# A change to a kernel

A Trainium2 kernel in raw Bass. Each change is traced through the code before it is run; then its result is given, and at the end why.

## The inputs

From the reference program:

~~~python
D_MODEL = 1024
BATCH = 1
SEQ = 512
DEPTH = 1
MIX_WIDTH = D_MODEL
GMLP_WIDTH = MIX_WIDTH // 2
RWKV_WIDTH = MIX_WIDTH - GMLP_WIDTH
HEAD_DIM = 64
GMLP_HEADS = GMLP_WIDTH // HEAD_DIM
RWKV_HEADS = RWKV_WIDTH // HEAD_DIM
CHUNK = 128
DECAY_LORA = 32
ICLR_LORA = 32
GATE_LORA = 96
RWKV_PROJ = 3 * RWKV_WIDTH + DECAY_LORA + ICLR_LORA + GATE_LORA
IN_WIDTH = 2 * GMLP_WIDTH + RWKV_PROJ
N_GROUPS = 4
EXPERTS_PER_GROUP = 8
N_EXPERTS = N_GROUPS * EXPERTS_PER_GROUP
TOP_K = 2
EXPERT_HIDDEN = 512
MOE_BLOCK = 128
RMS_EPS = 1e-6
LN_EPS = 1e-5
GN_EPS = 64e-5
DEPTH_2 = 2
PLE_DIM = 256
N_EVEN = (DEPTH_2 + 1) // 2
N_ODD = DEPTH_2 // 2
SSD_HEADS = 16
SSD_HEAD_DIM = 64
SSD_INNER = SSD_HEADS * SSD_HEAD_DIM
SSD_GROUPS = 2
SSD_HPG = SSD_HEADS // SSD_GROUPS
SSD_STATE = 128
SSD_CONV = 4
SSD_CHUNK = 128
SSD_XBC = SSD_INNER + 2 * SSD_GROUPS * SSD_STATE
SC_DIM = 1024
SC_CONV = 3
MIX_IN = SSD_INNER + SSD_XBC + SSD_HEADS + 3 * SC_DIM
MIX_OUT = SSD_INNER + SC_DIM
def setup_inputs(seed=0):
    out = dict(first_inputs(seed))
    for name, value in second_inputs(seed + 1).items():
        if name != "x":
            out[name + "_2"] = value
    return out
def setup_inputs(seed=0):
    import zlib
    import numpy as np
    out = dict(_drawn_inputs(seed))
    spreads = {}
    factors = {'ada_b': 4.974,
     'norm1_g': 3.462,
     'gmlp_ln_w': 7.621,
     'gmlp_ln_b': 29.05,
     'gmlp_bs': 3.46,
     'rwkv_w2': 6.962,
     'rwkv_a0': 2.727,
     'rwkv_k_k': 26.138,
     'rwkv_k_a': 5.449,
     'rwkv_gn_w': 27.071,
     'rwkv_gn_b': 46.335,
     'norm2_g': 3.524,
     'router_group_b': 8.0,
     'router_expert_b': 22.628,
     'ssd_conv_b_2': 8.0,
     'ssd_d_2': 4.399,
     'ssd_norm_w_2': 29.595,
     'b_qkv_2': 8.0,
     'attn_sinks_2': 8.0,
     'b_o_2': 5.052,
     'b_ple_gate_2': 8.0}
    for name, (base, spread) in spreads.items():
        noise = np.random.default_rng([zlib.crc32(name.encode()), seed]).standard_normal(out[name].shape)
        drawn = base * np.exp(spread * noise) if base else spread * noise
        out[name] = jnp.asarray(drawn.astype(out[name].dtype))
    for name, factor in factors.items():
        out[name] = (out[name] * factor).astype(out[name].dtype)
    return out
~~~

## The kernel

This version passes the check below. Parts that the changes do not touch are left out, as marked.

~~~python
from contextlib import ExitStack
import numpy as np
import concourse.bass as bass
from concourse import mybir
ALU = mybir.AluOpType
ACT = mybir.ActivationFunctionType
AX = mybir.AxisListType
F32 = mybir.dt.float32
I32 = mybir.dt.int32
F32R = mybir.dt.float32r
P = 128
SEQ = 512
# ... lines 13 to 15 left out
HD = 64
# ... lines 17 to 19 left out
UNIT = 2048
N_EXP = 32
# ... lines 22 to 24 left out
PAIRS = N_EXP // 2
LOW_ROWS = 64
# ... lines 27 to 30 left out
MAX_OVER = 2 * SEQ // (LOW_ROWS + 1)
OVER_STEPS = -(-(SEQ - LOW_ROWS) // P)
SBUF_AT = 16512
# ... lines 34 to 41 left out
QUARTER = UNIT // 4
PLAIN_GU = 2
S_AT = 2 * UNIT
FAST_AT = 3 * UNIT
A_AT = ((4 * UNIT, 8 * UNIT - 6 * QUARTER), (FAST_AT, 8 * UNIT - 6 * QUARTER))
# ... lines 47 to 49 left out
Q_CHANNELS = np.array([h * HD + d for h in Q_HEADS for d in range(HD)])
def chan(v):
    v = np.asarray(v).reshape(-1)
    n = -(-v.size // P)
    out = np.zeros((n * P,), v.dtype)
    out[: v.size] = v
    return out.reshape(n, P).T
def every(v):
    v = np.asarray(v).reshape(-1)
    return np.broadcast_to(v, (P, v.size))
def rows(w, k0, nk, cols):
    w = np.asarray(w)[k0 * P:(k0 + nk) * P][:, cols]
    return w.reshape(nk, P, -1).transpose(1, 0, 2)
def quarters(first, second, columns):
    return np.stack([rows(w, k0, 4, columns) for w, k0 in ((second, 0), (second, 4), (first, 0), (first, 4))], 1)
# ... lines 65 to 74 left out
] + [
    ("conv_w", 48, lambda a: np.concatenate([chan(a["ssd_conv_w_2"][0][t]) for t in range(4)], 1)),
    ("conv_b", 12, lambda a: chan(a["ssd_conv_b_2"][0])),
    ("sc_w", 24, lambda a: np.concatenate([chan(a["sc_conv_w_2"][0][t]) for t in range(3)], 1)),
    ("d_skip", 8, lambda a: chan(np.repeat(np.asarray(a["ssd_d_2"][0]), HD))),
# ... lines 80 to 83 left out
    ("b_q", 8, lambda a: chan(np.asarray(a["b_qkv_2"][0])[Q_CHANNELS])),
    ("b_k", 2, lambda a: chan(a["b_qkv_2"][0][1024:1280])),
    ("b_o", 8, lambda a: chan(a["b_o_2"][0])), ("b_ple", 16, lambda a: chan(a["b_ple_gate_2"])),
    ("router_w", 288, lambda a: np.concatenate(
        [rows(a["router_group_w"][0], 0, 8, slice(None)), rows(a["router_expert_w"][0], 0, 8, slice(None))], 2)),
    ("router_b", 36, lambda a: every(np.concatenate([a["router_group_b"][0], a["router_expert_b"][0]]))),
    ("b_v", 256, lambda a: every(a["b_qkv_2"][0][1280:1536])),
    ("sinks", 16, lambda a: every(np.asarray(a["attn_sinks_2"][0])[Q_HEADS])),
# ... lines 92 to 99 left out
def gm1(a):
    ws = np.asarray(a["gmlp_ws"][0]).transpose(2, 0, 1).reshape(P, 1024)
    return np.concatenate([ws, every(a["gmlp_ln_w"][0]), every(a["gmlp_ln_b"][0])], 1)
def gm2(a):
    out = np.zeros((P, 4, 512), np.float32)
    bs = np.asarray(a["gmlp_bs"][0])
# ... lines 106 to 108 left out
    out[0:32, 1] = np.asarray(a["rwkv_w2"][0])
    out[32:64, 1] = np.asarray(a["rwkv_a2"][0])
    out[:, 2] = every(a["rwkv_gn_w"][0])
    out[0:96, 3] = np.asarray(a["rwkv_g2"][0])
    return out.reshape(P, UNIT)
def moe_units(a):
# ... lines 115 to 122 stand in the diff
        plan.append((group, nk, nc, fill))
    def mat(group, key, layer, columns, k0=0, nk=KT):
        n = len(range(*columns.indices(1 << 20))) if isinstance(columns, slice) else len(columns)
        unit(group, nk, n, lambda a: rows(a[key][layer], k0, nk, columns))
# ... lines 127 to 144 left out
    for j in range(8):
        mat(("sc_ch", j), "w_in_mix_2", 0,
            np.r_[3600 + P * j:3728 + P * j, 4624 + P * j:4752 + P * j])
# ... lines 148 to 156 left out
    def ffn(layer):
        for half in range(2):
            for j in GATE_TILES[half]:
                if j < PLAIN_GU:
                    unit(("gu", layer, j), KT, 256, lambda a, j=j: np.concatenate(
                        [rows(a["w_ffn_gate_2"][layer], 0, 8, cols(P * j, P * j + P)),
                         rows(a["w_ffn_up_2"][layer], 0, 8, cols(P * j, P * j + P))], 2))
                else:
                    unit(("gu", layer, j), KT, 256, lambda a, j=j: quarters(
                        a["w_ffn_gate_2"][layer], a["w_ffn_up_2"][layer], cols(P * j, P * j + P)))
            for j in range(4):
                for k0, nk in HALF_UNITS[half]:
                    mat(("down", layer, half, j), "w_ffn_down_2", layer, cols(256 * j, 256 * j + 256), k0, nk)
# ... lines 170 to 177 left out
    for j in range(4):
        unit(("wo", j), KT, 256, lambda a, j=j: rows(
            np.asarray(a["w_o_2"][0])[Q_CHANNELS], 0, 8, cols(256 * j, 256 * j + 256)))
    ffn(1)
    return plan, n_first
PLAN, N_FIRST = dense_plan()
SPLIT_UNITS = [i for i, p in enumerate(PLAN) if p[0][0] not in ("ada",)]
SPLIT_NO = {i: n for n, i in enumerate(SPLIT_UNITS)}
UNITS_OF = {}
# ... lines 187 to 189 left out
FAST_NO = {u: i for i, u in enumerate(FAST)}
# ... lines 191 to 194 left out
def raw_plan():
    slot, use, before = ([None] * len(PLAN) for _ in range(3))
    last, uses = [None] * RAW, [0] * RAW
    for i, u in enumerate(LOAD_ORDER):
# ... lines 199 to 201 left out
        else:
            first_down = g[0] == "down" and g[2:] == (1, 0)
            ways = 2 if g[0] == "gu" or (g[0] == "down" and g[2] == 0) or first_down else\
                3 if g[0] in ("down", "ple_w") else 4
# ... lines 206 to 225 left out
LAST = PAIRS - 1
# ... lines 227 to 268 left out
        for which in ("mix", "ffn"):
# ... lines 270 to 302 left out
def build(nc, x_t, params, w_dense, p_t, w_moe, out_t, stop=None):
    ctx = ExitStack()
    with ctx:
        at_byte = [SBUF_AT]
# ... lines 307 to 319 left out
        gain = sb("gain", 64)
# ... lines 321 to 325 left out
        ident, ones, blk = (masks[:, P * i:P * i + P] for i in range(3))
# ... lines 327 to 333 left out
        def flat(lo, n):
            return arena[:, lo:lo + n]
        def area(lo, tiles):
            return arena[:, lo:lo + tiles * SEQ].rearrange("p (k t) -> p k t", k=tiles)
        X, H, SQA, YC = area(0, 8), area(4096, 8), area(8192, 8), area(22528, 8)
# ... lines 339 to 355 left out
        small = flat(sp + 4864, 512)
# ... lines 357 to 380 left out
        def parts_of(u, nk, nco):
            if u in FAST_NO:
                return fast_parts(A_AT[PLAN[u][0][1]][SPLIT_NO[u] % 2], 3 * QUARTER)
            if PLAN[u][0][0] == "down":
                return [v[:, 0:nk * nco].rearrange("p (k n) -> p k n", k=nk)
                        for v in fast_parts(A_AT[PLAN[u][0][1]][SPLIT_NO[u] % 2], 3 * QUARTER)]
            lo = 2 * (SPLIT_NO[u] % 2) * UNIT
            return [ring_r[:, lo + UNIT * i:lo + UNIT * i + nk * nco].rearrange("p (k n) -> p k n", k=nk)
                    for i in range(2)]
        def area_r(lo, tiles):
            if (lo, tiles) not in rounded:
                rounded[lo, tiles] = nc.alloc_sbuf_tensor_at(f"rounded{lo}_{tiles}", [P, tiles * SEQ], F32R,
                                                             offset=arena_at + 4 * lo)
# ... lines 394 to 396 left out
        class Ahead:
            def __init__(self, cut):
                self.cut, self.n, self.limit = cut, 0, N_FIRST - 1
# ... lines 400 to 407 left out
        def part_ready(eng, name, k):
            eng.wait_ge(sem("x_lo"), PART_NO[(name, k)] + 1)
        def part_hi_ready(eng, name, k):
            eng.wait_ge(sem("x_hi"), PART_NO[(name, k)] + 1)
        g1_at, g2_at = ((RAW + 2 * (SPLIT_NO[last_unit(g)] % 2)) * UNIT for g in (("zu", 1), ("zu", 0)))
        G1, G2 = ring[:, g1_at:g1_at + UNIT], ring[:, g2_at:g2_at + UNIT].rearrange("p (k n) -> p k n", k=4)
        LORAS = [(("lora_wa",), 64, 0), (("lora_g",), 96, 2)]
        VTMP = flat(sp, 2048)
        DECAY = -float(np.exp(-0.5))
# ... lines 417 to 421 left out
        MROW0, MROW = flat(sp, 2048), small
        H_P = parts(o + 3 * 2048, o + 5 * 2048, 8)
        CONV_P, GN_P = parts(14336, 4096, 4), parts(6144, 24576, 4)
        XI = flat(24576, 1024)
        XTS = [ring[:, g1_at + UNIT:g1_at + UNIT + 1024], flat(25600, 1024)]
        ABS = [t.rearrange("p (h t) -> p h t", h=8)
               for t in (ring[:, g1_at + UNIT + 1024:g1_at + 2 * UNIT], flat(18432, 1024))]
        AKS = [t.rearrange("p (h a t) -> p h a t", h=8, a=2)
               for t in (ring[:, g2_at + UNIT:g2_at + 2 * UNIT], flat(20480, 2048))]
# ... lines 431 to 453 left out
        FILLED_XT = [(0, 32, 32, 64), (64, 96, 96, P), (0, 64, 64, P)]
        SIDE, OVER = PAIRS, PAIRS + SIDE_SLOTS
        BLOCKS = OVER + MAX_OVER
# ... lines 457 to 463 stand in the diff
        side_i = ints[:, 88:88 + SIDE_SLOTS]
        side_in = ints[:, 92:92 + SIDE_SLOTS]
        order_i = ints[:, 96:96 + PAIRS]
# ... lines 467 to 489 left out
        ROW, BLK, EO = take_small(8), take_small(8), take_small(MAX_OVER + 1)
        DESC = take_small(8)
        EID, PAIR = take_small(32), take_small(8)
# ... lines 493 to 504 left out
        NONE = float(4 * SEQ)
# ... lines 506 to 511 left out
        OVER_LE = msmall[:, over_at:over_at + 32 * MAX_OVER].rearrange("p (b e) -> p b e", e=32)
        XG = [flat(MB + 6656 + 1024 * i, 1024) for i in range(2)]
        HB = [flat(21504 + 512 * i, 512) for i in range(2)]
        YS = [flat(12800, 1024), flat(13824, 512)]
# ... lines 516 to 520 left out
        def block_tile(b):
            n = BUFFER_OF[b]
            r = RING_BUFFER[n] if n < 4 else n
            t = ring[:, 2 * UNIT * r:2 * UNIT * (r + 1)] if n < 4 else flat((24576, 28672, 4096, 8192)[n - 4], 2 * UNIT)
            return t.rearrange("p (e n) -> p e n", e=2)
        def block_in(b):
            return sem(f"m_in{BUFFER_OF[b]}")
        def comb_bank(n):
            return bank(("comb", n)) if n < 4 else psD[:, (n - 4) // 2, (n - 4) % 2, :]
        def comb_at(k, m):
            return comb_bank(2 * m + k // 4)[:, P * (k % 4):P * (k % 4) + P]
        YG = [flat(4096 + 1024 * i, 1024) for i in range(4)] + [flat(28672 + 1024 * i, 1024) for i in range(4)]
        ZERO = YL = flat(17920, 1024)
        TOKEN = LAST_W = flat(20736, SEQ)
        DIAG = [flat(23296 + SEQ * c, SEQ) for c in range(2)]
        LAST_V = flat(33224, 2)
        SPREAD = flat(33232, P)
        w_rows = [psA[:, 1 + 2 * c, :] for c in range(2)]
        SQ3 = area(MB + 15360, 8)
        gate_bank, up_bank, y_banks = psD[:, 0, 0, :], psD[:, 0, 1, :], psD[:, 1, :, :]
        x_banks, h_bank = psA[:, 0:2, :], psA[:, 2, :]
        side_bank, y_side = psA[:, 2, :], psA[:, 3, :]
        XO, SG, HO = flat(16896, 1024), HB[0], flat(22528, 512)
# ... lines 544 to 565 left out
        def fill_target(name):
            what, p = name
            if what[0] == "x":
                return x_tiles(p % 2, what == "xs")
# ... lines 570 to 577 stand in the diff
            for n in range(4):
# ... lines 579 to 585 stand in the diff
                if l == 6:
                    token_rows_on_chip(sp_)
                if l == 7:
                    sp_.wait_ge(sem("rows_out"), 16 * 4)
                    filled_in(sp_, ("x", 0))
                if p > 0 and p not in pair_at:
                    sp_.wait_ge(sem("moe_consts"), 2)
# ... lines 593 to 601 stand in the diff
            n_over = sp_.value_load(over_i[0:1, MAX_OVER:MAX_OVER + 1], min_val=0, max_val=MAX_OVER)
# ... lines 603 to 613 stand in the diff
            sp_.wait_ge(sem("y_stored1"), 16 * SIDE_SLOTS)
            for m in range(4):
                for c in range(2):
                    sp_.dma_start(YG[4 * c + m], pair_rows[P * (4 * c + m):P * (4 * c + m + 1), :])\
                       .then_inc(sem(f"y_in{m}"), 16)
            load_dense(N_FIRST + 1)
            block_done(sp_, ("d", 1, LAST))
        def gather(pool, e, buf):
            return pool.indirect_dma_start(buf, None, token_rows,
                                           bass.IndirectOffsetOnAxis(ap=idx[:, e:e + 1], axis=0),
                                           bounds_check=SEQ - 1, oob_is_err=False)
        def gather_side(pool, p):
            return pool.indirect_dma_start(XG[1][0:64], None, token_rows,
                                           bass.IndirectOffsetOnAxis(ap=side_in[0:64, p:p + 1], axis=0),
                                           bounds_check=SEQ - 1, oob_is_err=False)
        side_rows = pair_rows.rearrange("r (h n) -> (r h) n", h=2)
        def scatter_side(pool, p):
            return pool.indirect_dma_start(side_rows, bass.IndirectOffsetOnAxis(ap=side_i[:, p:p + 1], axis=0),
                                           YS[1], None, bounds_check=4 * SEQ - 1, oob_is_err=False)
        def scatter(pool, e, buf):
            return pool.indirect_dma_start(pair_rows, bass.IndirectOffsetOnAxis(ap=pair_i[:, e:e + 1], axis=0),
# ... lines 635 to 643 left out
        def moe_pool(pool, step):
# ... lines 645 to 647 left out
            step(pool.iota(EID, [[1, 32]], base=0, channel_multiplier=0, allow_small_or_imprecise_dtypes=True))
            step(pool.iota(KEY0, [[-1, PAIRS]], base=PAIRS - 1, channel_multiplier=0,
                           allow_small_or_imprecise_dtypes=True))
            step(pool.memset(KEY0[:, 0:1], -float(4 * SEQ * PAIRS)))
            step(pool.memset(SLOT0, float(SIDE_AT[0])))
# ... lines 653 to 668 left out
            step(pool.tensor_tensor(PAIR_P, bc(SLOT, [P, PAIRS, PAIRS], 1), bc(EID[:, 0:PAIRS], [P, PAIRS, PAIRS], 2),
                                    ALU.subtract))
            step(pool.tensor_scalar(PAIR_P, PAIR_P, 0.0, None, ALU.is_equal))
            step(pool.tensor_tensor(PAIR_P, PAIR_P, bc(EID[:, 0:PAIRS], [P, PAIRS, PAIRS], 1), ALU.mult))
            half = PAIRS // 2
            while half:
                step(pool.tensor_tensor(PAIR_P[:, :, 0:half], PAIR_P[:, :, 0:half], PAIR_P[:, :, half:2 * half], ALU.add))
                half //= 2
# ... lines 677 to 714 left out
            n_over = pool.value_load(over_i[0:1, MAX_OVER:MAX_OVER + 1], min_val=0, max_val=MAX_OVER)
            with pool.If(n_over > 0):
                for b in range(MAX_OVER):
# ... lines 718 to 721 left out
        def moe_act(act, step, root, ahead, x_hi):
            for k in range(KT):
                act.wait_ge(sem("x_mixed"), k + 1)
                act.activation(SQA[:, k, :], X[:, k, :], ACT.Square).then_inc(sem("sq2"), 1)
            root(stat)
# ... lines 727 to 751 left out
            def y_copy(p):
# ... lines 753 to 757 left out
                dst = YL if p == LAST else YS[0]
                act.activation(dst.rearrange("p (h n) -> p h n", h=2), y_banks, ACT.Copy).then_inc(sem("y_copied"), 1)
            take_rows(("x", 0))
            for p in range(PAIRS):
# ... lines 762 to 766 left out
                    take_rows(("x", p + 1))
                if p > 0:
                    take_rows(("h", p - 1))
                    y_copy(p - 1)
# ... lines 771 to 777 stand in the diff
                with act.Fori(0, MAX_OVER) as b:
                    act.wait_ge(sem("o_pe"), b * 4 + 1)
                    act.activation(XO, x_banks, ACT.Copy).then_inc(sem("o_xe"), 1)
                    act.wait_ge(sem("o_pe"), b * 4 + 2)
# ... lines 782 to 790 left out
            ahead(N_FIRST)
            for m in range(1, 4):
                scale_rows(m)
            for m in range(4):
                for k in range(KT):
# ... lines 796 to 811 stand in the diff
            ready(dve, ("ss", 2))
            by_token(("ss", 2), PRE2)
            step(dve.tensor_scalar(stat, stat, 1.0 / D, 1e-6, ALU.mult, ALU.add))
            inv_sqrt(dve.nop(), stat)
# ... lines 816 to 818 left out
            for k in range(KT):
                dve.scalar_tensor_tensor(H[:, k, :], X[:, k, :], gain[:, k:k + 1], bank(sb2),
# ... lines 821 to 826 left out
            take(lgb, dve.tensor_copy(LGT[0:36], bank(lgb)[0:36]))
# ... lines 828 to 830 left out
            take(lgb, dve.tensor_tensor(LG, bank(lgb)[:, 0:144].rearrange("p (m e) -> p m e", m=4),
                                        bc(pc("router_b"), [P, 4, 36], 1), ALU.add))
            def top(values, top_v, diff, weight, onehot, n):
                step(dve.tensor_reduce(top_v, values, AX.X, ALU.max))
# ... lines 835 to 837 left out
                step(dve.tensor_reduce(T4, weight, AX.X, ALU.max))
# ... lines 839 to 843 left out
            step(dve.tensor_reduce(SEL, TMP, AX.X, ALU.add))
# ... lines 845 to 860 left out
            take(rk, dve.tensor_tensor(RK, BASE, inside, ALU.add))
            two = CNT.rearrange("p (q o) -> p q o", o=2)
            step(dve.tensor_tensor(KEY, two[:, :, 0], two[:, :, 1], ALU.max))
            step(dve.scalar_tensor_tensor(KEY, KEY, float(PAIRS), KEY0, ALU.mult, ALU.add))
            step(dve.tensor_tensor(PAIR_2, bc(KEY, [P, PAIRS, PAIRS], 1), bc(KEY, [P, PAIRS, PAIRS], 2), ALU.is_gt))
            step(dve.tensor_reduce(RANK, PAIR_2, AX.X, ALU.add))
            step(dve.tensor_scalar(SLOT, RANK, float(PAIRS - SIDE_AT[0]), -float(PAIRS - 1), ALU.is_ge, ALU.mult))
# ... lines 868 to 871 left out
            def places(column, row):
                for value, chosen in ((column, BLK), (row, ROW)):
                    step(dve.tensor_tensor(TB, OHAB, bc(value.rearrange("p m e -> p (m e)"), [P, 2, P], 1), ALU.mult))
                    step(dve.tensor_reduce(chosen, TB.rearrange("p c (m e) -> p (c m) e", m=4), AX.X, ALU.add))
# ... lines 876 to 882 left out
            step(dve.tensor_scalar(HIGH, RK, float(LOW_ROWS), float(LOW_ROWS), ALU.is_ge, ALU.mult))
# ... lines 884 to 886 left out
            step(dve.tensor_scalar(IN_FIRST, BLK, 0.0, float(P), ALU.is_gt, ALU.mult))
# ... lines 888 to 896 left out
            take(ix, dve.tensor_scalar(idv, bank(ix)[:, 0:PAIRS], NONE, None, ALU.add))
            step(dve.tensor_scalar(idt, idv, float(SEQ), -float(SEQ), ALU.is_ge, ALU.mult))
            dve.tensor_tensor(idx[:, 0:PAIRS], idt, idv, ALU.add).then_inc(sem("routed"), 1)
            dve.tensor_copy(pair_i[:, 0:PAIRS], idv)
            for c in range(2):
                dve.tensor_scalar(LAST_V[:, c:c + 1], idv[:, LAST:LAST + 1], -float(SEQ * c), None, ALU.add)
            step(dve.tensor_copy(RANK_E.rearrange("p (q o) -> p q o", o=2), bc(RANK, [P, PAIRS, 2], 2)))
            step(dve.tensor_scalar(MORE, RANK_E, float(SIDE_SLOTS), float(SIDE_ROWS), ALU.is_lt, ALU.mult))
            step(dve.scalar_tensor_tensor(LEFT, CNT, -float(LOW_ROWS), MORE, ALU.add, ALU.subtract))
            step(dve.tensor_scalar(OVB, LEFT, 0.0, None, ALU.is_gt))
            for n in range(1, OVER_STEPS):
                step(dve.scalar_tensor_tensor(OVB, LEFT, float(n * P), OVB, ALU.is_gt, ALU.add))
# ... lines 909 to 911 left out
            step(dve.tensor_scalar(BAS, BAS, float(OVER - 1 - SIDE), None, ALU.add))
            step(dve.tensor_scalar(HIGH, RK, float(LOW_ROWS), None, ALU.is_ge))
            step(dve.scalar_tensor_tensor(BASE, HIGH, -float(LOW_ROWS), bc(ROW0, [P, 4, 32], 1), ALU.mult, ALU.add))
            step(dve.tensor_scalar(MORE, MORE, float(LOW_ROWS), None, ALU.add))
            step(dve.tensor_tensor(OHS, RK, bc(MORE, [P, 4, 32], 1), ALU.subtract))
            step(dve.tensor_scalar(QQ, OHS, 0.0, None, ALU.is_ge))
            for n in range(1, OVER_STEPS):
                step(dve.scalar_tensor_tensor(QQ, OHS, float(n * P), QQ, ALU.is_ge, ALU.add))
            step(dve.tensor_tensor(TA, QQ, bc(BAS, [P, 4, 32], 1), ALU.add))
            step(dve.scalar_tensor_tensor(TA, QQ, 0.0, TA, ALU.is_gt, ALU.mult))
            step(dve.tensor_scalar(RANK_E, RANK_E, float(SIDE), None, ALU.add))
# ... lines 923 to 926 left out
            step(dve.scalar_tensor_tensor(OHS, QQ, -float(P), OHS, ALU.mult, ALU.add))
            step(dve.tensor_scalar(OHS, OHS, float(P), None, ALU.add))
# ... lines 929 to 933 left out
            step(dve.tensor_reduce(GS, GE, AX.X, ALU.add))
# ... lines 935 to 939 left out
            def late_places():
                dve.wait_ge(sem("late_idx"), 1)
                step(dve.tensor_scalar(LATE_V, side_bank[:, 0:LATE], NONE, None, ALU.add))
                step(dve.tensor_scalar(LATE_T, LATE_V, float(SEQ), -float(SEQ), ALU.is_ge, ALU.mult))
# ... lines 944 to 947 left out
                for q in range(4):
                    at_q = slice(32 * (q - q % 2), 32 * (q - q % 2) + 32)
                    step(dve.tensor_scalar(SIDE_V[32 * q:32 * q + 32], LATE_V[at_q, 0:SIDE_SLOTS], 2.0, float(q % 2),
                                           ALU.mult, ALU.add))
                dve.tensor_copy(side_i, SIDE_V).then_inc(sem("routed"), 1)
            def overflow_blocks():
                step(dve.tensor_tensor(OVER_LE, bc(INC, [P, MAX_OVER, 32], 1), bc(EID[:, 0:MAX_OVER], [P, MAX_OVER, 32], 2),
# ... lines 955 to 960 stand in the diff
                if p in SIDE_AT:
                    dve.wait_ge(sem("gu_done"), side_count(p))
                else:
# ... lines 964 to 981 left out
            def last_weights():
                dve.wait_ge(sem("moe_consts"), 3)
                dve.wait_ge(sem("last_w"), 3)
                for c in range(2):
                    step(dve.scalar_tensor_tensor(DIAG[c], TOKEN, LAST_V[:, c:c + 1], w_rows[c],
# ... lines 987 to 1006 left out
            n_over = dve.value_load(over_i[0:1, MAX_OVER:MAX_OVER + 1], min_val=0, max_val=MAX_OVER)
            with dve.If(n_over > 0):
                with dve.Fori(0, MAX_OVER) as b:
                    dve.wait_ge(sem("o_sg"), b + 1)
                    dve.tensor_tensor(HB[1], SG, up_bank, ALU.mult).then_inc(sem("o_h"), 1)
# ... lines 1012 to 1022 stand in the diff
                   .then_inc(sem("y_summed"), 1)
            sum_rows(0)
            ahead(N_FIRST)
            sum_rows(1)
            for m in range(4):
                if m in (1, 2):
                    sum_rows(m + 1)
                for k in range(KT):
                    dve.wait_ge(sem("combined"), 2 * m + k // 4 + 1)
# ... lines 1032 to 1041 stand in the diff
                if k < KT:
                    dve.scalar_tensor_tensor(X[:, k, :], X[:, k, :], pc("final_g", k), small[:, :],
                                             ALU.mult, ALU.mult).then_inc(sem("x_final"), 1)
                if k >= 1:
                    x_lo("x0", k - 1, X0_P, X[:, k - 1, :])
            ahead(N_FIRST + 1)
# ... lines 1048 to 1050 left out
        def moe_tensor(pe, aux, filled, dense, colsum, product, keep_clock, spread):
            out = aux(("ss", 2))
            for k, src in enumerate([PRE2, SQA[:, 6, :], SQA[:, 7, :]]):
                pe.wait_ge(sem("presum" if k == 0 else "sq2"), 1 if k == 0 else 6 + k)
                mm = pe.matmul(out, ones, src, start=(k == 0), stop=(k == 2))
# ... lines 1056 to 1079 left out
            filled(pe.matmul(out[:, P:2 * P], ones, sums, start=True, stop=True))
# ... lines 1081 to 1096 left out
            def down(tiles):
# ... lines 1098 to 1112 left out
            def fill(name):
                what, p = name
                if what[0] == "x":
                    pe.wait_ge(sem(f"xg_in{int(what == 'xs')}"), 16 * (p if what == "x" else sides_before(p) + 1))
                    src = XG[what == "xs"]
# ... lines 1118 to 1121 left out
                else:
                    pe.wait_ge(sem("h_done"), main_count(p) if what == "h" else side_count(p))
                    src = HB[what == "hs"]
# ... lines 1125 to 1127 left out
                for k in range(KT if what[0] == "x" else 4):
                    rows_ = src[0:P if what in ("x", "h") else 64, P * k:P * k + P]
# ... lines 1130 to 1140 left out
            def gate_up_block(j, p):
                b = ("gu", j, p)
                pe.wait_ge(block_in(b), 16 * BUFFER_USE[b])
# ... lines 1144 to 1172 left out
            def down_block(i, p):
                b = ("d", i, p)
                pe.wait_ge(block_in(b), 16 * BUFFER_USE[b])
# ... lines 1176 to 1242 left out
            with pe.If(n_over > 0):
                pe.wait_ge(sem("y_copied"), PAIRS)
                pe.wait_ge(sem("y_side_copied"), SIDE_SLOTS)
                with pe.Fori(0, MAX_OVER) as b:
# ... lines 1247 to 1250 left out
                    gate_up([over_tile(j) for j in range(4)]).then_inc(sem("o_pe"), 1)
# ... lines 1252 to 1261 left out
            def square_sum(m):
                blk_ = slice(P * m, P * m + P)
# ... lines 1264 to 1429 left out
        def second_act(act, step, root, ahead, x_hi):
# ... lines 1431 to 1443 left out
            act.activation(gain[0:16, 56:57], pc("a_log")[0:16], ACT.Exp).then_inc(sem("dt_exp"), 1)
# ... lines 1445 to 1451 left out
            for q in range(12):
# ... lines 1453 to 1456 left out
                dst = YS2[:, q, :] if q < 8 else BC[:, q - 8, :]
# ... lines 1458 to 1460 left out
                act.activation(dst, dst, ACT.Silu).then_inc(sem("xbc_done"), 1)
# ... lines 1462 to 1522 left out
            def layer_norm(n, root_done=lambda: None, part_done=lambda k: None):
                for k in range(KT):
                    act.wait_ge(sem("ln_c"), KT * n + k + 1)
                    act.activation(SQ2K[:, k, :], X[:, k, :], ACT.Square).then_inc(sem("ln_sq"), 1)
# ... lines 1527 to 1530 left out
                def add_bias(k):
                    part_ready(act, (("gu", "ple")[n % 2], layer), k)
                    act.activation(X[:, k, :], X[:, k, :], ACT.Identity, bias=bias[k]).then_inc(sem("ln_x"), 1)
# ... lines 1534 to 1694 left out
        def second_vector(dve, step, take, inv_sqrt, ahead, x_lo, by_token):
# ... lines 1696 to 1768 left out
            for q in range(12):
                g, b = ("xbc", q // 2), q % 2
                dst = YS2[:, q, :] if q < 8 else BC[:, q - 8, :]
# ... lines 1772 to 1845 left out
            def ys_lo(j):
                part_hi_ready(dve, "ys", j)
                dve.tensor_tensor(YS_LO[:, j, :], YS2[:, j, :], YS_HI[j], ALU.subtract)\
                   .then_inc(sem("x_lo"), 1)
# ... lines 1850 to 1873 left out
            def layer_norm(n):
# ... lines 1875 to 1889 left out
                for k in range(KT + 1):
# ... lines 1891 to 1893 left out
                    if k >= 1:
                        part_hi_ready(dve, (("gu", "ple")[n % 2], layer), k - 1)
                        dve.scalar_tensor_tensor(X_P[1][:, k - 1, :], X[:, k - 1, :],
                                                 pc(f"ln_{which}_b", 8 * layer + k - 1), X_P[0][:, k - 1, :],
                                                 ALU.add, ALU.subtract).then_inc(sem("x_lo"), 1)
# ... lines 1899 to 1920 left out
            for layer in range(2):
# ... lines 1922 to 1929 left out
                def input_sums():
# ... lines 1931 to 1939 left out
                    for i in range(4):
# ... lines 1941 to 1945 left out
                        dve.tensor_tensor(SUM_P[1][:, cs], SUMS[i], SUM_P[0][:, cs], ALU.subtract)\
                           .then_inc(sem("x_lo"), 1)
# ... lines 1948 to 1976 left out
                def hidden_lo(s):
# ... lines 1978 to 1980 left out
                    dve.tensor_tensor(lo_, CB[s % 2][:, 0:2, :], hi, ALU.subtract).then_inc(sem("x_lo"), 1)
# ... lines 1982 to 1988 left out
                def plain_lo(j):
                    part_hi_ready(dve, ("hid", layer), j)
                    dve.tensor_tensor(HID_P[1][:, j, :], TH[j], HID_P[0][:, j, :], ALU.subtract)\
                       .then_inc(sem("x_lo"), 1)
# ... lines 1993 to 2104 left out
        def second_tensor(pe, aux, filled, dense, colsum, weights, product, tile_of, spread_stat, keep_clock):
# ... lines 2106 to 2158 left out
            for j in range(8):
# ... lines 2160 to 2167 left out
                for o_ in range(2):
                    h = 2 * j + o_
                    for c in range(4):
                        cs = slice(P * c, P * c + P)
                        dst = out[HD * o_:HD * o_ + HD, cs]
# ... lines 2173 to 2374 left out
        def _(sp_):
            sp_.dma_start(XF, x_t).then_inc(sem("x_in"), 16)
            sp_.dma_start(par[:, :], params).then_inc(sem("par_in"), 16)
            def load(i):
                _, nk, nco, _ = PLAN[i]
                slot, before = RAW_SLOT[i], RAW_BEFORE[i]
                if before is not None:
# ... lines 2382 to 2390 left out
                    if slot == 3 and done:
                        sp_.wait_ge(sem("units_done"), last_unit(("down", layer_of(done[-1]), 1, 3)) + 1)
# ... lines 2393 to 2395 left out
            for i in LOAD_ORDER[:N_FIRST]:
# ... lines 2397 to 2402 left out
                if i == last_unit(("zu", 1)) + RAW:
                    for n, h in ((1, 0), (0, 1)):
                        at = g1_at if n == 0 else g2_at
                        sp_.wait_ge(sem("units_done"), last_unit(("zu", h)) + 1)
                        sp_.dma_start(ring[:, at:at + UNIT], w_dense[len(PLAN) + n]).then_inc(sem(f"gm{n + 1}_in"), 16)
# ... lines 2408 to 2418 left out
            step = Steps(pool, sem("pool_step"))
# ... lines 2420 to 2487 left out
        def _(act):
            step = Steps(act, sem("act_step"))
            roots = [0]
            def root(ap):
                roots[0] += 1
                act.wait_ge(sem("root_in"), roots[0])
                act.activation(ap, ap, ACT.Sqrt).then_inc(sem("root_out"), 1)
            def cut(n):
# ... lines 2496 to 2500 left out
                src = raw_quarters(FAST_NO[u], 1, 3) if u in FAST_NO else ring_of(u, nk, nco)
                act.activation(parts_of(u, nk, nco)[0], src, ACT.Copy).then_inc(sem("w_hi"), 1)
            ahead = Ahead(cut)
            ahead.limit = last_unit(("zu", 1))
            def x_hi(dst, src, **kw):
                act.activation(dst, src, ACT.Identity if kw else ACT.Copy, **kw).then_inc(sem("x_hi"), 1)
            act.wait_ge(sem("x_in"), 16)
            act.activation(SQAF[:, 0:2048], XF[:, 0:2048], ACT.Square).then_inc(sem("sq1"), 1)
            act.wait_ge(sem("pool_step"), 1)
# ... lines 2510 to 2527 left out
            def halves(name, h, buf, first):
                ahead.enter((name, h))
                group_ready(act, (name, h))
                for b in range(2):
                    n = first + 2 * h + b
                    act.activation(buf[:, 2 * h + b, :], dbank((name, h))[:, b, :], ACT.Identity,
                                   scale=gain[:, 8 + n:9 + n]).then_inc(sem("shift_a"), 1)
                if (name, h) != ("r", 0):
                    ahead.leave((name, h))
            def lora(g, w, i, n):
                ahead.enter(g)
                group_ready(act, g)
                act.activation(LO[0:w, i, :], dbank(g)[0:w, 0, :], ACT.Identity,
                               scale=gain[0:w, 8 + n:9 + n]).then_inc(sem("shift_a"), 1)
# ... lines 2542 to 2565 left out
            act.activation(gain[:, 32:48], gain[:, 48:64], ACT.Exp, scale=DECAY).then_inc(sem("chunk_gain"), 1)
# ... lines 2567 to 2605 left out
            def chain_copy(name, c, dst, src):
                chain_ready(act, name, c)
                act.activation(dst, src, ACT.Copy).then_inc(sem("chain_free"), 1)
# ... lines 2609 to 2663 left out
        def _(dve):
            step = Steps(dve, sem("dve_step"))
            asked = [0]
            def inv_sqrt(ins, ap):
                asked[0] += 1
                ins.then_inc(sem("root_in"), 1)
                dve.wait_ge(sem("root_out"), asked[0])
                step(dve.reciprocal(ap, ap))
            def ask_root():
                asked[0] += 1
                dve.nop().then_inc(sem("root_in"), 1)
                return asked[0]
            def inverse(count, ap):
                dve.wait_ge(sem("root_out"), count)
                step(dve.reciprocal(ap, ap))
            def take(name, ins):
                ins.then_inc(freed(name), 1)
                dve.wait_ge(freed(name), AUX_NO[name] // 4 + 1)
            def by_token(name, scratch):
# ... lines 2683 to 2686 left out
            def cut(n):
# ... lines 2688 to 2691 left out
                src = raw_quarters(FAST_NO[u], 1, 3) if u in FAST_NO else ring_of(u, nk, nco)
                dve.tensor_tensor(lo_, src, hi, ALU.subtract).then_inc(sem("w_lo"), 1)
            ahead = Ahead(cut)
            ahead.limit = last_unit(("zu", 1))
            def x_lo(name, k, both, src):
                part_hi_ready(dve, name, k)
                dve.tensor_tensor(both[1][:, k, :], src, both[0][:, k, :], ALU.subtract).then_inc(sem("x_lo"), 1)
# ... lines 2699 to 2711 left out
            def normed(tiles):
                for k in tiles:
                    ins = dve.tensor_tensor(H[:, k, :], X[:, k, :], small[:, :], ALU.mult)
# ... lines 2715 to 2781 left out
            half = small[:, 64:80]
# ... lines 2783 to 2898 left out
            def both(m):
# ... lines 2900 to 2920 left out
            def level_5(d):
                for q in range(2):
# ... lines 2923 to 2931 left out
                    take(n_, dve.tensor_tensor(XTS[d % 2][:, qs], XTS[d % 2][:, qs], bank(n_), ALU.add))
            def level_6(d):
                for q in range(2):
# ... lines 2935 to 2937 left out
                    take(n_, dve.tensor_tensor(XTS[d % 2][:, qs], XTS[d % 2][:, qs], bank(n_), ALU.add))
                    dve.nop().then_inc(sem("x_new"), 1)
            def new_state(c):
                chain_ready(dve, "st", c)
                fac = gain[:, 32:48].rearrange("p (j c) -> p j c", c=4)[:, :, c:c + 1].to_broadcast([P, 4, P])
# ... lines 2943 to 2952 left out
            def centred(c):
                n_ = ("gnm", c)
                ready(dve, n_)
                take(n_, dve.scalar_tensor_tensor(chunk(V, c), bank(n_).rearrange("p (j t) -> p j t", j=4), -1.0 / HD,
                                                  chunk(V, c), ALU.mult, ALU.add))
                dve.nop().then_inc(sem("gn_c"), 1)
            def variance(c):
# ... lines 2960 to 2962 left out
                take(n_, dve.tensor_scalar(chunk_norm(c), bank(n_)[rows_, 0:P], 1.0 / HD, 64e-5, ALU.mult, ALU.add))
                return ask_root()
            def scales(c, asked_at):
                inverse(asked_at, chunk_norm(c))
                dve.nop().then_inc(sem("norm"), 1)
            def normed(c):
# ... lines 2969 to 2971 left out
                take(n_, dve.tensor_tensor(v, v, bank(n_).rearrange("p (j t) -> p j t", j=4), ALU.mult))
# ... lines 2973 to 2976 left out
                take(g_, dve.tensor_tensor(v, v, bank(g_).rearrange("p (j t) -> p j t", j=4), ALU.mult))
                if c >= 2:
                    dve.nop().then_inc(sem("y_halves"), 1)
            def yc_lo(k, dst, src, hi):
                part_hi_ready(dve, "yc", k)
                dve.tensor_tensor(dst, src, hi, ALU.subtract).then_inc(sem("x_lo"), 1)
# ... lines 2983 to 3002 left out
            ahead.limit = N_FIRST - 1
# ... lines 3004 to 3009 left out
            for h in range(4):
                ahead.enter(("w_out", h))
                group_ready(dve, ("w_out", h))
                for b in range(2):
                    j = 2 * h + b
                    dve.scalar_tensor_tensor(X[:, j, :], dbank(("w_out", h))[:, b, :], mod[:, 16 + j:17 + j],
                                             X[:, j, :], ALU.mult, ALU.add).then_inc(sem("x_mixed"), 1)
                dve.wait_ge(sem("x_mixed"), 2 * h + 2)
                dve.nop().then_inc(group_freed(("w_out", h)), 1)
# ... lines 3019 to 3025 stand in the diff
        @block.tensor
        def _(pe):
            done_aux = [0]
# ... lines 3029 to 3045 left out
            def keep_clock(bank_, n):
                for _ in range(n):
                    pe.matmul(bank_, ones, masks[:, 0:SEQ], start=True, stop=True)
            def dense(group, rhs, widths=(P, P), at=None, order=lambda k: k, part=None, half_done=None):
# ... lines 3050 to 3054 left out
                units = UNITS_OF[group]
                k0, total = 0, sum(nk for _, nk, _ in units)
                for i, (u, nk, nco) in enumerate(units):
# ... lines 3058 to 3079 left out
            def tile_of(both):
                return lambda k: (both[0][:, k, :], both[1][:, k, :])
            def colsum(name, src, tiles, m=ones, ready_at=None):
                out = aux(name)
                for k in range(tiles):
                    if ready_at is not None:
                        pe.wait_ge(sem(ready_at[0]), ready_at[1](k))
                    mm = pe.matmul(out, m, src(k), start=(k == 0), stop=(k == tiles - 1))
# ... lines 3088 to 3095 left out
            def modulation(c, j, unit):
                out = aux(("mr", c, j))
                u, nk, nco = UNITS_OF[("ada", unit)][0]
# ... lines 3099 to 3112 left out
            pe.wait_ge(sem("pool_step"), 1)
# ... lines 3114 to 3288 left out
            def half(lv, d):
# ... lines 3290 to 3352 left out
            def w_out(h, k0, k1):
# ... lines 3354 to 3359 left out
                for b in range(2):
                    for k in range(k0, k1):
                        both = CONV_P if k < 4 else GN_P
# ... lines 3363 to 3451 left out
~~~

## The check

Each version is built for the chip and then run in the instruction-level simulator with its race detector on. The run must end, and the outputs must be finite and agree with the reference within bounds. A version can fail by a data race, a semaphore race, a deadlock, NaN or inf, wrong values, a read of memory that it has not written, or a refusal by the build. The simulator fills memory that was never written with NaN and refuses most reads of bytes that still belong to an earlier tile.

## Change 1, to the kernel above

~~~diff
--- before.py
+++ after.py
@@ -115,8 +115,9 @@
     w = {key: np.asarray(a[f"moe_w_{key}"][0]) for key in ("gate", "up", "down")}
     both = np.concatenate([w[key].reshape(N_EXP, 4, 2, P, HID).transpose(0, 1, 3, 2, 4) for key in ("gate", "up")], 4)
     down = w["down"].reshape(N_EXP, 2, 2, P, D).transpose(0, 1, 3, 2, 4)
-    return np.ascontiguousarray(
-        np.concatenate([both.reshape(N_EXP, 4, P, UNIT), down.reshape(N_EXP, 2, P, UNIT)], 1).astype(np.float32))
+    units = np.concatenate([both.reshape(N_EXP, 4, P, UNIT), down.reshape(N_EXP, 2, P, UNIT)], 1)
+    by_pair = units.reshape(PAIRS, 2, 6, P, UNIT).transpose(0, 2, 3, 1, 4)
+    return np.ascontiguousarray(by_pair.astype(np.float32))
 def dense_plan():
     plan = []
     def unit(group, nk, nc, fill):
@@ -457,7 +458,8 @@
         X0_P = parts(14336, 27648, 8)
         token_rows = nc.dram_tensor("token_rows", (SEQ, D), F32, kind="Internal").ap()
         pair_rows = nc.dram_tensor("pair_rows", (2 * SEQ, D), F32, kind="Internal").ap()
-        ints = nc.alloc_sbuf_tensor_at("ints", [P, 112], I32, offset=at_byte[0])
+        ints = nc.alloc_sbuf_tensor_at("ints", [P, 144], I32, offset=at_byte[0])
+        over_pair, over_half = (ints[:, 112 + 16 * i:112 + 16 * i + MAX_OVER] for i in range(2))
         idx = ints[:, 0:BLOCKS]
         over_i = ints[:, 36:37 + MAX_OVER]
         pair_i = ints[:, 52:52 + BLOCKS]
@@ -570,8 +572,8 @@
             return h_tiles(what == "hs")
         def bc(ap, shape, axis):
             return ap.unsqueeze(axis).to_broadcast(shape)
-        def expert_unit(e, j, tile):
-            return tile, w_moe[e, j].rearrange("e p n -> p (e n)")
+        def expert_unit(q, e, j, tile):
+            return tile, w_moe[q, j, :, e].rearrange("q p e n -> p (q e n)")
         def over_tile(j):
             return flat(24576 + UNIT * (j % 4), UNIT)
         def token_rows_on_chip(eng):
@@ -579,7 +581,6 @@
                 eng.wait_ge(sem(f"aux_free{n}"), (AUX_NO[("ht", 3, 1)] - n) // 4 + 1)
         def moe_sync(sp_, load_dense):
             sp_.wait_ge(sem("units_done"), N_FIRST)
-            pair_weights = w_moe.rearrange("(q e) u p n -> q e u p n", e=2)
             pair_at = {}
             for l, b in enumerate(LOADS):
                 kind, j, p = b
@@ -593,9 +594,10 @@
                     pair_at[p] = sp_.value_load(order_i[0:1, p:p + 1], min_val=0, max_val=PAIRS - 1)
                 if l >= BLOCK_SLOTS:
                     block_done(sp_, BLOCK_ORDER[l - BLOCK_SLOTS])
-                unit = pair_weights[0:1, :, j + 4 * (kind == "d")] if p == 0 else\
-                    pair_weights[bass.ds(pair_at[p], 1), :, j + 4 * (kind == "d")]
-                sp_.dma_start(block_tile(b), unit.rearrange("q e p n -> p (q e) n")).then_inc(block_in(b), 16)
+                unit = w_moe[0:1, j + 4 * (kind == "d")] if p == 0 else\
+                    w_moe[bass.ds(pair_at[p], 1), j + 4 * (kind == "d")]
+                sp_.dma_start(block_tile(b).rearrange("p e n -> p (e n)"), unit.rearrange("q p e n -> p (q e n)"))\
+                   .then_inc(block_in(b), 16)
             block_done(sp_, ("gu", 2, LAST))
             load_dense(N_FIRST)
             sp_.wait_ge(sem("over_ready"), 1)
@@ -603,11 +605,12 @@
             with sp_.If(n_over > 0):
                 sp_.wait_ge(sem("m_used"), len(BLOCK_ORDER))
                 for b in range(MAX_OVER):
-                    ex = sp_.value_load(over_i[0:1, b:b + 1], min_val=0, max_val=N_EXP - 1)
+                    pair_ = sp_.value_load(over_pair[0:1, b:b + 1], min_val=0, max_val=PAIRS - 1)
+                    half = sp_.value_load(over_half[0:1, b:b + 1], min_val=0, max_val=1)
                     for j in range(6):
                         if j == 4:
                             sp_.wait_ge(sem("o_pe"), b * 4 + 2)
-                        dst, src = expert_unit(bass.ds(ex, 1), j, over_tile(j))
+                        dst, src = expert_unit(bass.ds(pair_, 1), bass.ds(half, 1), j, over_tile(j))
                         sp_.dma_start(dst, src).then_inc(sem("o_weights"), 16)
                     sp_.wait_ge(sem("o_stored"), (b + 1) * 16)
             sp_.wait_ge(sem("y_stored0"), 16 * PAIRS)
@@ -771,7 +774,6 @@
                     silu(p)
             take_rows(("h", PAIRS - 1))
             ahead.limit = len(PLAN)
-            act.activation(gain[:, 31:32], ones[:, 0:1], ACT.Sqrt)
             n_over = act.value_load(over_i[0:1, MAX_OVER:MAX_OVER + 1], min_val=0, max_val=MAX_OVER)
             y_copy(LAST)
             with act.If(n_over > 0):
@@ -796,16 +798,15 @@
                     act.wait_ge(sem("x_moe"), KT * m + k + 1)
                     act.activation(SQ3[:, k, P * m:P * m + P], X[:, k, P * m:P * m + P], ACT.Square)\
                        .then_inc(sem("sq3"), 1)
-                if m > 1:
-                    root(small[:, P * (m - 2):P * (m - 1)])
-                if m == 2:
-                    ahead(N_FIRST + 1)
-            for m in (2, 3):
-                root(small[:, P * m:P * m + P])
+                if m > 0:
+                    root(small[:, P * (m - 1):P * m])
+            root(small[:, 3 * P:4 * P])
             for k in range(KT):
                 act.wait_ge(sem("x_final"), k + 1)
                 x_hi(X0_P[0][:, k, :], X[:, k, :])
-        def moe_vector(dve, step, take, inv_sqrt, ahead, x_lo, by_token):
+                if k == 3:
+                    ahead(N_FIRST + 1)
+        def moe_vector(dve, step, take, inv_sqrt, ask_root, inverse, ahead, x_lo, by_token):
             dve.nop().then_inc(sem("moe_start"), 1)
             step(dve.memset(HB[1], 0.0))
             step(dve.scalar_tensor_tensor(gain[:, 0:8], mod[:, 32:40], 1.0, pc("norm2_g"), ALU.add, ALU.mult))
@@ -955,6 +956,13 @@
                                        ALU.is_le))
                 step(dve.tensor_reduce(EO[:, 0:MAX_OVER], OVER_LE, AX.X, ALU.add))
                 step(dve.tensor_scalar(EO[:, 0:MAX_OVER], EO[:, 0:MAX_OVER], float(N_EXP - 1), None, ALU.min))
+                step(dve.tensor_reduce(EID[:, 0:MAX_OVER], OVER_LE.rearrange("p b (q o) -> p b q o", o=2)[:, :, :, 1],
+                                       AX.X, ALU.add))
+                step(dve.tensor_scalar(EID[:, 0:MAX_OVER], EID[:, 0:MAX_OVER], float(PAIRS - 1), None, ALU.min))
+                step(dve.tensor_copy(over_pair, EID[:, 0:MAX_OVER]))
+                step(dve.scalar_tensor_tensor(EO[:, 0:MAX_OVER], EID[:, 0:MAX_OVER], -2.0, EO[:, 0:MAX_OVER],
+                                              ALU.mult, ALU.add))
+                step(dve.tensor_copy(over_half, EO[:, 0:MAX_OVER]))
                 step(dve.tensor_copy(EO[:, MAX_OVER:MAX_OVER + 1], INC[:, 31:32]))
                 dve.tensor_copy(over_i[:, 0:MAX_OVER + 1], EO[:, 0:MAX_OVER + 1]).then_inc(sem("over_ready"), 1)
             def hidden_rows(p):
@@ -1012,11 +1020,11 @@
                     dve.wait_ge(sem("o_pe"), b * 4 + 3)
                     dve.tensor_copy(HO, h_bank).then_inc(sem("o_hte"), 1)
                     dve.wait_ge(sem("o_stored"), (b + 1) * 16)
-            def mean_root(m):
+            def mean(m):
                 blk_ = slice(P * m, P * m + P)
                 dve.wait_ge(sem("ss3"), m + 1)
                 step(dve.tensor_scalar(small[:, blk_], comb_bank(m)[:, 0:P], 1.0 / D, 1e-6, ALU.mult, ALU.add))
-                inv_sqrt(dve.nop(), small[:, blk_])
+                return ask_root()
             def sum_rows(m):
                 dve.wait_ge(sem("y_scaled"), m + 1)
                 dve.scalar_tensor_tensor(YG[m], YG[4 + m], W2[:, m, :], YG[m], ALU.mult, ALU.add)\
@@ -1032,10 +1040,13 @@
                     dve.scalar_tensor_tensor(X[:, k, P * m:P * m + P], comb_at(k, m),
                                              mod[:, 40 + k:41 + k], X[:, k, P * m:P * m + P],
                                              ALU.mult, ALU.add).then_inc(sem("x_moe"), 1)
-                if m > 1:
-                    mean_root(m - 2)
-            mean_root(2)
-            mean_root(3)
+                if m in (1, 2):
+                    asked_ = mean(m - 1)
+            inverse(asked_, small[:, 0:2 * P])
+            asked_ = mean(2)
+            mean(3)
+            inverse(asked_, small[:, 2 * P:3 * P])
+            inverse(asked_ + 1, small[:, 3 * P:4 * P])
             for k in range(4):
                 dve.nop().then_inc(freed(("comb", k)), 1)
             for k in range(KT + 1):
@@ -3019,7 +3030,7 @@
             if stop == 1:
                 dve.nop().then_inc(sem("result"), 1)
                 return
-            moe_vector(dve, step, take, inv_sqrt, ahead, x_lo, by_token)
+            moe_vector(dve, step, take, inv_sqrt, ask_root, inverse, ahead, x_lo, by_token)
             if stop == 2:
                 return
             second_vector(dve, step, take, inv_sqrt, ahead, x_lo, by_token)
~~~

### Trace

1. The hunks in order.
- `moe_units`: the DRAM layout goes from (32, 6, P, 2048) to (16, 6, P, 2, 2048).
- `ints`: 112 to 144 columns; new views `over_pair`, `over_half`.
- `expert_unit`: takes pair, half and unit.
- `moe_sync`: `pair_weights` goes; block loads index `w_moe[q, unit]`, with a flat [P, 4096] destination.
- Overflow loop: two `value_load`s in place of one.
- `moe_act`: the Sqrt into `gain[:, 31:32]` goes; roots come one block earlier; `ahead(N_FIRST + 1)` moves after the fourth `x_hi`.
- `overflow_blocks`: five DVE instructions, overwriting `EID[:, 0:15]`.
- `mean_root` becomes `mean`, split into ask and inverse; call sites and signature change.

2. Layout. `units` is (32, 6, P, 2048). Its reshape to (16, 2, 6, P, 2048) and transpose(0, 2, 3, 1, 4) give [q, unit, p, e, n] with expert 2q + e. Old block loads took `q e p n -> p (q e) n`, hence [P, 2, 2048] with e before n. New ones take `w_moe[q:q+1, u]` = [1, P, 2, 2048] to `p (q e n)`, 4096 contiguous values. The destination `block_tile(b)` is a flat slice split as (e n), merged back the same way. Element (p, e, n) keeps its place.

3. Overflow source. `w_moe[ds(pair,1), j, :, ds(half,1)]` is [1, P, 1, 2048], flattened to [P, 2048], which matches `over_tile`'s 2048 columns. Could grouping q with e and n fail because their strides do not merge? Both leading members have size 1, and the former `e p n -> p (e n)` likewise merged a size-one member of unrelated stride. Two register offsets enter one address, and fifteen trips hold up to thirty loaded values beside the `pair_at` ones. No printed line gives a register limit and the Trainium skill states none for this. The `w_moe` declaration is also not printed.

4. Indices. MAX_OVER = 1024 // 65 = 15. `over_pair` is columns 112 to 126, `over_half` 128 to 142, both inside 144. The highest printed older view, `order_i`, ends at 112. The growth is 128 bytes per partition; the allocator lines after `ints` are left out.

5. Arithmetic. OVER_LE[b, e] = INC[e] <= b, with INC an inclusive running count, so the true entries form a prefix of length E, the expert. Summing odd entries gives floor(E/2): E = 0 gives 0, E = 5 gives entries 1 and 3, so 2, and half 5 - 4 = 1. For an unused block E = 32: EO is capped at 31, the pair 16 capped at 15, half 31 - 30 = 1. All values lie within the `value_load` bounds. The strided view [P, 15, 16] reduced over X gives [P, 15], matching the output. All operands are SBUF, and the fp32-to-int32 copies hold small whole numbers.

6. Ordering of these writes. Each new instruction stands in `step`, which counts completion on `dve_step`, as the skill's VectorE page demands for same-engine read-after-write. The last `over_i` copy still increments `over_ready`, after the stepped writes. SP runs `sp_.wait_ge(sem("over_ready"), 1)` before the If, hence before both new loads. Visibility is closed by that wait.

7. Does anyone still need EID? The comparison against EID in `overflow_blocks` precedes the overwrite, and nothing later in that function wants the iota. Pool reads `EID[:, 0:PAIRS]` while building PAIR_P, from SLOT, which sorts pairs. `order_i` follows from that routing. The call site of `overflow_blocks` and Pool lines 677 to 714 are left out, so a late Pool read cannot be excluded, but none is printed. This is the least covered access.

8. Removed Sqrt. It only wrote a gain column, with no increment or wait. No printed line reads column 31. The table load a function needs is placed before it by the compiler, according to the skill's ScalarE page, so later roots stay right.

9. Counts of roots. ACT: m = 0 none; m = 1 root of block 0; m = 2 block 1; m = 3 block 2; then block 3: four. DVE: mean(0) after m = 1, mean(1) after m = 2, mean(2), mean(3): four asks, in the same order. With R earlier asks, they are R+1 to R+4. The first inverse waits for R+2, the next R+3, and `asked_ + 1` is R+4. ScalarE is strict FIFO, and each `root_out` increment is on the Sqrt itself, so R+2 covers both halves of `small[:, 0:256]`.

10. Can this cycle? DVE m = 1 first issues `sum_rows(2)`, adds its eight X tiles, then mean(0) waits `ss3 >= 1`. ACT has squared block 0 at m = 0 and, after block 1, waits for ask R+1. DVE needs no `root_out` inside the loop. At m = 2 DVE issues `sum_rows(3)` before mean(1), so block 3's input is available to PE. After the loop inverse R+2 needs ACT's root at m = 2, which needs only mean(1). ACT then squares block 3 and waits for R+3, which DVE asks right after that inverse. R+4 follows ss3 = 4, needing sq3 = 32, all squared before ACT's root for R+3. This closes provided PE does block 0's sum before combining block 3. PE's loop is left out; the old DVE asked block 0 only after `sum_rows(3)`, so the order is not proven by the passing version, though the old pipelining points to interleaved sums.

11. PSUM and `small`. mean(0) reads comb bank 0 after `ss3`, while combine for m = 2 and 3 uses psD banks 4 to 7. mean(1) reads bank 1 the same way. DVE writing `small[:, 128:256]` while ACT roots columns 0 to 127 touches disjoint bytes. mean(0) now writes `small` one block earlier; `sp` is unprinted, so overlap with YG cannot be formed. `step` completes each scaling before the asking nop, so the sequencer-only nop does not run ahead of the data.

12. Moved `ahead(N_FIRST + 1)`. ACT k = 3 waits `x_final >= 4`. DVE at k = 3 issues it before `x_lo` 2, whose x_hi part ACT has already given. ACT then cuts the unit once loaded and goes on to k = 4. DVE's own cut follows its whole loop. Formerly ACT cut before any of these x_hi, so SP's load does not depend on x_hi parts 4 to 7. Later writing into the ring is only safer towards its old readers.

13. Names: `ask_root` and `inverse` are defined in the DVE body and passed in the signature's order; `inv_sqrt` keeps its use for `stat`.

14. Weighing. No printed line fails. The riskiest new access is the EID overwrite, preceded by its stepped last printed read; next are PE's unseen order and the double register index. The `over_ready` wait closes the new loads, and the ask counts balance. The forecast is a pass.

Verdict before the run: it passes the check (chance of passing: 77 in 100).

### Result

The version failed with a data race.

~~~text
RaceCondition: Single-core race (core 0)
WRITE(arena_57) without proper synchronization with prior op READ(arena_57) which is Pool instruction #85, but this WRITE is only synchronized with Pool instructions through #82.
Prior Instruction I-2209 :  PL TensorTensor wait:S[pool_step]>=76 out=[dt.float32@arena_57_set+21248:[[33600, 128], [1, 256]]] in=[dt.float32@arena_57_set+21248:[[33600, 128], [1, 256]], dt.float32@arena_57_set+14204:[[33600, 128], [0, 16], [1, 16]]] op=AluOpType.mult  update:S[pool_step]++1
Current Instruction I-6412 : DVE TensorReduce wait:S[dve_step]>=301 out=[dt.float32@arena_57_set+14204:[[33600, 128], [1, 15]]] in=[dt.float32@arena_57_set+13109:[[33600, 128], [32, 15], [2, 16]]] op=AluOpType.add axis=AxisListType.X  update:S[dve_step]++1
~~~

## Trying a fix

The message sets a DVE write against an earlier Pool read of the same bytes. I-2209, which waits for `pool_step>=76`, is Pool's `ALU.mult` on `PAIR_P`; its second input, at 14204 with pattern [0, 16], [1, 16], is `bc(EID[:, 0:PAIRS], ...)`. I-6412, which waits for `dve_step>=301`, is the added odd-entry `tensor_reduce`; its output, 15 columns at 14204, is `EID[:, 0:MAX_OVER]`. DVE is ordered only after Pool #82, and the read is #85. Step 7 saw this reader but asked only for a later one; its `step` waits order DVE against DVE alone. The following `min` writes the same columns. The repair here gives the pair numbers storage that Pool does not read. `OVER_LE[:, :, 0]` serves: the full sum has already consumed it, and the odd sum does not read it. A wait on Pool would also do, with a count past the `pool_step>=76` for which I-2209 waits.

~~~diff
--- before.py
+++ after.py
@@ -957,9 +957,9 @@
                 step(dve.tensor_reduce(EO[:, 0:MAX_OVER], OVER_LE, AX.X, ALU.add))
                 step(dve.tensor_scalar(EO[:, 0:MAX_OVER], EO[:, 0:MAX_OVER], float(N_EXP - 1), None, ALU.min))
-                step(dve.tensor_reduce(EID[:, 0:MAX_OVER], OVER_LE.rearrange("p b (q o) -> p b q o", o=2)[:, :, :, 1],
+                step(dve.tensor_reduce(OVER_LE[:, :, 0], OVER_LE.rearrange("p b (q o) -> p b q o", o=2)[:, :, :, 1],
                                        AX.X, ALU.add))
-                step(dve.tensor_scalar(EID[:, 0:MAX_OVER], EID[:, 0:MAX_OVER], float(PAIRS - 1), None, ALU.min))
-                step(dve.tensor_copy(over_pair, EID[:, 0:MAX_OVER]))
-                step(dve.scalar_tensor_tensor(EO[:, 0:MAX_OVER], EID[:, 0:MAX_OVER], -2.0, EO[:, 0:MAX_OVER],
+                step(dve.tensor_scalar(OVER_LE[:, :, 0], OVER_LE[:, :, 0], float(PAIRS - 1), None, ALU.min))
+                step(dve.tensor_copy(over_pair, OVER_LE[:, :, 0]))
+                step(dve.scalar_tensor_tensor(EO[:, 0:MAX_OVER], OVER_LE[:, :, 0], -2.0, EO[:, 0:MAX_OVER],
                                               ALU.mult, ALU.add))
                 step(dve.tensor_copy(over_half, EO[:, 0:MAX_OVER]))
~~~

No added instruction writes `EID` any more, so Pool's read has no rival among them. The 15 outputs lie 32 columns apart at even entry 0, while the reduce reads entries 1, 3 to 31, so no input byte is overwritten. Sums, caps and step counts stay as they were, and no space is added. What remains is the rest of change 1, hidden so far, among it the run of the loads with two register indices, the new root order against PE's loop, and `small` written earlier. A pass is more likely than not. Chance of passing: 82 in 100.

The patched version passed the check.

The run confirms that the pair numbers can live in column 0 of each `OVER_LE` row and that the rest of change 1 passes with them there; the patched version was not run on a chip. The patch cures the fault: `overflow_blocks` no longer writes `EID`, so it needs no order after that Pool read and none is added. It gives up no overlap and no part of the change. That no left-out line needs the old contents of column 0 of `OVER_LE` after the full sum rests on the run, not on the printed code.

## Why change 1 failed

Engines run independently and are ordered only through semaphores; the rule comes from the Trainium skill's overview. Before the change these lines were safe beside that Pool read because DVE only read `EID` there, and these two reads need no order.

A chip has the same unordered pair: a DVE write landing first would give Pool wrong multipliers, and so probably a wrong pair order (not run; the lines from `PAIR_P` to `order_i` are not all printed). Whether the timing ever allows it is not shown.

The trace in hindsight. Step 7 reached the exact pair: "Pool reads `EID[:, 0:PAIRS]` while building PAIR_P". It then dropped it with "a late Pool read cannot be excluded, but none is printed". The printed multiply was itself a read that could come late. That `order_i` follows from that routing does not order the DVE write: no wait of DVE on that Pool work was quoted. `overflow_blocks` prints none: its lines carry `step`, DVE's own counter, and at the end the increment of `over_ready`, which orders later readers and not earlier ones.

Step 14 calls the overwrite "preceded by its stepped last printed read". That holds only for DVE's own read, the `OVER_LE` comparison. The `PAIR_P` read is counted on `pool_step`, for which no wait by DVE is quoted, so "No printed line fails" was false as well.

To carry over. When a change reuses a constant buffer as scratch, list every other engine that reads it and quote the wait, direct or through a third engine, by which the new writer learns that each of the earlier reads has ended; the writer's own step counter does not cover another engine.
